# A change to a kernel

A Trainium2 kernel in raw Bass. Each change is traced through the code before it is run; then its result is given, and at the end why.

## The inputs

From the reference program:

~~~python
D_MODEL = 2048
BATCH = 1
SEQ = 256
DEPTH = 1
CHUNK = 64
D_MIX = D_MODEL
D_LRU = D_MIX // 2
N_LRU_HEADS = 8
LRU_HEAD_DIM = D_LRU // N_LRU_HEADS
D_SC = D_MIX - D_LRU
N_SC_GROUPS = 16
SC_GROUP_DIM = D_SC // N_SC_GROUPS
LRU_CONV_W = 4
SC_CONV_W = 3
RG_C = 8.0
D_FF = 5632
EPS = 1e-6
D_IN = 2 * D_LRU + 3 * D_SC
kernel_name = "hybrid_rglru_shortconv_macaron_block"
_drawn_inputs = setup_inputs
def setup_inputs(seed: int = 0) -> dict:
    key = jax.random.key(seed)
    ks = jax.random.split(key, 32)
    f32 = jnp.float32
    def nrm(k, shape, fan_in):
        return jax.random.normal(k, shape, f32) * (fan_in ** -0.5)
    def gain(k, shape):
        return 1.0 + 0.05 * jax.random.normal(k, shape, f32)
    L = DEPTH
    u = jax.random.uniform(ks[20], (L, D_LRU), f32, 0.9, 0.999)
    a0 = u ** (1.0 / RG_C)
    lam = jnp.log(a0) - jnp.log1p(-a0)
    return {
        "x": jax.random.normal(ks[0], (BATCH, SEQ, D_MODEL), f32),
        "ffn1_pre_g": gain(ks[1], (L, D_MODEL)),
        "ffn1_w_gate": nrm(ks[2], (L, D_MODEL, D_FF), D_MODEL),
        "ffn1_w_up": nrm(ks[3], (L, D_MODEL, D_FF), D_MODEL),
        "ffn1_w_down": nrm(ks[4], (L, D_FF, D_MODEL), D_FF),
        "ffn1_post_g": gain(ks[5], (L, D_MODEL)),
        "mix_pre_g": gain(ks[6], (L, D_MODEL)),
        "w_in": nrm(ks[7], (L, D_MODEL, D_IN), D_MODEL),
        "lru_conv_w": nrm(ks[8], (L, LRU_CONV_W, D_LRU), LRU_CONV_W),
        "lru_conv_b": 0.01 * jax.random.normal(ks[9], (L, D_LRU), f32),
        "lru_w_r": nrm(ks[10], (L, N_LRU_HEADS, LRU_HEAD_DIM, LRU_HEAD_DIM), LRU_HEAD_DIM),
        "lru_b_r": 0.01 * jax.random.normal(ks[11], (L, N_LRU_HEADS, LRU_HEAD_DIM), f32),
        "lru_w_i": nrm(ks[12], (L, N_LRU_HEADS, LRU_HEAD_DIM, LRU_HEAD_DIM), LRU_HEAD_DIM),
        "lru_b_i": 0.01 * jax.random.normal(ks[13], (L, N_LRU_HEADS, LRU_HEAD_DIM), f32),
        "lru_lambda": lam,
        "sc_conv_w": nrm(ks[14], (L, SC_CONV_W, D_SC), SC_CONV_W),
        "w_out": nrm(ks[15], (L, D_MIX, D_MODEL), D_MIX),
        "mix_post_g": gain(ks[16], (L, D_MODEL)),
        "ffn2_pre_g": gain(ks[17], (L, D_MODEL)),
        "ffn2_w_gate": nrm(ks[18], (L, D_MODEL, D_FF), D_MODEL),
        "ffn2_w_up": nrm(ks[19], (L, D_MODEL, D_FF), D_MODEL),
        "ffn2_w_down": nrm(ks[21], (L, D_FF, D_MODEL), D_FF),
        "ffn2_post_g": gain(ks[22], (L, D_MODEL)),
    }
def setup_inputs(seed=0):
    import zlib
    import numpy as np
    out = dict(_drawn_inputs(seed))
    spreads = {}
    factors = {'lru_conv_b': 3.309, 'lru_b_r': 64.0, 'lru_b_i': 52.549, 'ffn2_post_g': 3.577}
    for name, (base, spread) in spreads.items():
        noise = np.random.default_rng([zlib.crc32(name.encode()), seed]).standard_normal(out[name].shape)
        drawn = base * np.exp(spread * noise) if base else spread * noise
        out[name] = __import__('jax').numpy.asarray(drawn.astype(out[name].dtype))
    for name, factor in factors.items():
        out[name] = (out[name] * factor).astype(out[name].dtype)
    return out
~~~

## The kernel

This version passes the check below. Parts that the changes do not touch are left out, as marked.

~~~python
import concourse.bass as bass
from concourse import mybir
from contextlib import ExitStack
P = 128
TOK = 2
W = 512
GK = 2
SLOTS = 4
EPS = 1e-6
def hybrid_block_kernel(nc, x, f1_pre, f1_wg, f1_wu, f1_wd, f1_post, mix_pre, w_in, conv_w, conv_b,
                        w_r, b_r, w_i, b_i, lam, sc_w, w_out, mix_post, f2_pre, f2_wg, f2_wu, f2_wd,
                        f2_post, out):
    f32, f32r = mybir.dt.float32, mybir.dt.float32r
    ALU, ACT, AX = mybir.AluOpType, mybir.ActivationFunctionType, mybir.AxisListType
    ds = bass.ds
    D, F = f1_wg.shape[1], f1_wg.shape[2]
# ... lines 17 to 20 left out
    T = TOK * P
    KD, KF = D // P, F // P
    MC = W // P
    NC = D // W
    FC = F // W
    JC = DL // W
    GP, GF = KD // GK, KF // GK
# ... lines 28 to 36 left out
    before, uses, last_use, count = [], [], [None] * SLOTS, [0] * SLOTS
# ... lines 38 to 42 left out
    class Place:
        def __init__(self, g0, it=0, stride=0):
            self.g0, self.it, self.stride = g0, it, stride
        def slot(self, j):
            return slots[self.g0 + j]
        def count(self, j):
            return self.it * self.stride + (self.g0 + j + 1)
        def first(self, j):
            return before[self.g0 + j] is None
        def freed(self, j):
            return self.it * self.stride + (before[self.g0 + j] + 1)
        def loaded(self, j):
            g = self.g0 + j
            per = 16 * (uses[g + self.stride] - uses[g]) if self.stride else 0
            return self.it * per + 16 * uses[g]
# ... lines 58 to 71 stand in the diff
    FORM[0, "D2"] = n_forms
# ... lines 73 to 82 stand in the diff
    for k in range(SLOTS, GF - 2, 2):
        KK += [k + 1, k]
    DS = tuple(g for g, k in enumerate(KK) if k % 2 == 0 and (SLOTS + 2 if g < GF else SLOTS) <= k < GF - 2)
    ND, NF_D = len(DS), (GF - 2 - SLOTS) // 2
    N1, N5, N6, N7, N2, N4, N3, N8 = range(8)
    S1, S2, S4, D1 = range(4)
# ... lines 89 to 95 stand in the diff
    w_in_v, w_out_v = rows(w_in), rows(w_out)
    x_v, out_v = rows(x), rows(out)
    keep = nc.dram_tensor("resid_keep", [P, TOK, D], f32, kind="Internal").ap()
    ctx = ExitStack()
    with ctx:
        def sb(name, shape, dt=f32):
            return ctx.enter_context(nc.sbuf_tensor(name, shape, dt))
        def sem(name):
            return ctx.enter_context(nc.semaphore(name))
        ring_at = (nc.sbuf_base + 31) // 32 * 32
        raw = sb("raw", [P, SLOTS, GK, W])
        w_hi = sb("w_hi", [P, SLOTS, GK, W], f32r)
# ... lines 108 to 129 left out
        first = (nc.sbuf_base + 31) // 32 * 32
# ... lines 131 to 143 left out
        xf32, _ = at("xf32", [P, n_forms, 2, P], 0)
        x32, _ = at("x32", [P, KD, T], o)
        tsum, _ = at("tsum", [P, 2, 3, W], o)
# ... lines 147 to 153 left out
        u_raw = [over(f"u_raw{n}", [P, 2, 4, W], f32, a) for n, a in enumerate((ring_at, resid_at))]
# ... lines 155 to 176 left out
        D_FORMS = (slice(0, NF_D - 1), slice(NF_D - 1, NF_D))
# ... lines 178 to 183 left out
        def unit(ring_of, p):
            return ring_of[p % 4 // 2][:, p % 2]
# ... lines 186 to 214 left out
        def part(t):
            return slice(t * P, t * P + P)
# ... lines 217 to 257 left out
        y_ready = sem("y_ready")
        y_hi = sem("y_hi")
# ... lines 260 to 267 stand in the diff
        sums_done = sem("sums_done")
        t_hi_done, t_lo_done = sem("t_hi_done"), sem("t_lo_done")
# ... lines 270 to 276 left out
        form_sum, form_hi, form_lo = sem("form_sum"), sem("form_hi"), sem("form_lo")
# ... lines 278 to 287 left out
        rest_ready = sem("rest_ready")
        rest_added = sem("rest_added")
# ... lines 290 to 296 stand in the diff
        def pair_sem(f, g):
            return (ds_count(f, g) - 1) % 2
# ... lines 299 to 301 left out
            return NU * f + p + 1
        def ds_count(f, p):
# ... lines 304 to 322 stand in the diff
            3 * KD + HEADS * n for n in (0, TAPS_A, TAPS_A + 1, TAPS_A + 2, TAPS_A + 3, TAPS_A + 4))
        HI_FIRST = ("split:0 hi:0 split:1 hi:1 split:2 split:3 hi:2 hi:3 split:4 hi:4 split:5 hi:5 "
# ... lines 325 to 347 left out
        def _(sync):
# ... lines 349 to 353 left out
            def load_gain(g, first=0, end=D):
                sync.dma_start(gpost[:, first:end], g[:, first:end].broadcast_to([P, end - first])).then_inc(gpost_in, 16)
# ... lines 356 to 369 left out
            def ffn(f):
                up, down = starts[f"up{f + 1}"], starts[f"down{f + 1}"]
                w_gate, w_up, w_down = ffn_w[f]
                for j in range(GP):
                    load_chunk(Place(up), w_gate, 0, [j])
# ... lines 375 to 379 left out
                for j in range(GP):
                    load_chunk(Place(up + GP), w_up, 0, [j])
                    if f == 1 and j == 3:
# ... lines 383 to 391 stand in the diff
                        sync.wait_ge(unit_used, unit_count(f, (0, HALVES - 1), 4 + g))
                    else:
# ... lines 394 to 397 left out
                    k, b = GK * KK[g], d_raw[d_place(g)]
                    if g in DS:
                        sync.dma_start(b[:, B12], w_down[:, k + 1, first + W:first + 2 * W]
# ... lines 401 to 404 left out
                    else:
                        sync.dma_start(b.rearrange("p (k n) c -> p k (n c)", k=GK),
                                       w_down[:, k:k + GK, first:first + 2 * W]).then_inc(d_full[g % 4], 16)
# ... lines 408 to 421 left out
            def load_half(f, w, q):
                it, c = q
                for p in range(GP):
                    if q[1] == 0 and p < 4:
                        old = Place(starts[f"up{f + 1}"])
                        if p < 2:
                            sync.wait_ge(lo_ready, old.count(2 * GP - 3 + 2 * p))
                        elif p == 2:
                            sync.wait_ge(blk_sq, NBLK * (2 * f + 1))
                            if f:
                                sync.wait_ge(resid_kept, 16)
# ... lines 433 to 447 stand in the diff
                        sync.dma_start(raw_u[:, B21:B22 + 1].rearrange("p n c -> p (n c)"),
                                       w[:, GK * p, cols(0, 2)]).then_inc(unit_raw[p % 4], 16)
                        sync.dma_start(raw_u[:, B11], w[:, GK * p + 1, cols(0, 1)]).then_inc(unit_raw[p % 4], 16)
                    else:
                        sync.dma_start(raw_u.rearrange("p (k n) c -> p k (n c)", k=GK),
                                       w[:, GK * p:GK * p + GK, cols(0, 2)]).then_inc(unit_raw[p % 4], 16)
            X_LOADS = ((0, 1), (2,), (3,), (4, 5, 6, 7), (), (), (), ())
            ffn(0)
            for q, (kind, jc) in enumerate(Z):
# ... lines 457 to 473 left out
        def _(pool):
# ... lines 475 to 495 left out
            def forms(f):
                for k, (t, c) in enumerate(BLOCKS):
                    pool.wait_ge(blk_lo, NBLK * 2 * f + k + 1)
                    tiles = slice(MC * c, MC * c + MC)
                    pool.tensor_tensor(x32[:, tiles, part(t)], xT_hi[:, tiles, part(t)].bitcast(f32),
                                       xT_lo[:, tiles, part(t)].bitcast(f32), ALU.add).then_inc(x32_done, 1)
                pool.wait_ge(x32_done, NBLK * (f + 1))
                def form(name, p):
                    return xf32[:, FORM[p, name]:FORM_END:6, 1]
                def tile(p, k, t):
                    return x32[:, 2 * p + k:KD:4, part(t)]
                base = NF * f
                pool.tensor_tensor(form("D1", 0), tile(0, 1, 0), tile(0, 1, 1), ALU.subtract).then_inc(form_sum, 1)
                pool.tensor_tensor(xf32[:, FORM[0, "D2"], 1], x32[:, 0, part(0)], x32[:, 0, part(1)], ALU.subtract
                                   ).then_inc(form_sum, 1)
                pool.tensor_tensor(form("D1", 1), tile(1, 1, 0), tile(1, 1, 1), ALU.subtract).then_inc(form_sum, 1)
                pool.tensor_tensor(form("D2", 1), tile(1, 0, 0), tile(1, 0, 1), ALU.subtract).then_inc(form_sum, 1)
                pool.tensor_tensor(form("S1", 0), tile(0, 1, 1), tile(0, 0, 1), ALU.add).then_inc(form_sum, 1)
                pool.wait_ge(form_sum, base + 5)
# ... lines 515 to 529 stand in the diff
                    pool.wait_ge(d_b12[n], d_pairs(f, g))
                    pool.dma_start(d_raw[d_place(g)][:, B12], ffn_w[f][2][:, GK * KK[g] + 1, first:first + W],
                                   accum_op=ALU.add).then_inc(d_pair[n], 16)
# ... lines 533 to 549 left out
        def _(act):
# ... lines 551 to 590 left out
            def hand_over(r):
                pl = Place(starts[PHASE[r]])
                act.wait_ge(cst_ready, min(r, 1) + 1)
                for what, n in order(HI_FIRST if r == 0 else HI):
                    if what == "split":
                        split(pl, n)
                    elif what == "hi":
# ... lines 598 to 600 left out
            def hidden_copy(f, r, src, first, t):
                act.wait_ge(hid_xp, r)
                tiles = slice(first, first + MC) if isinstance(first, int) else ds(first, MC)
                sc.copy(hT32[:, tiles, part(t)], bank(src).rearrange("p (m q) -> p m q", q=P)).then_inc(hT_out, 1)
            def pair_copy(f, q, n, src=XB):
                t, k = n // 2, n % 2
                it, c = q
                i = c // 2 - 1
# ... lines 609 to 615 stand in the diff
                    act.wait_ge(form_sum, NF * f + n + 1)
                    sc.copy(xf[:, FORMS[n], 0], xf32[:, FORMS[n], 1]).then_inc(form_hi, 1)
            FORMS_AT = {GP + 5: (0, 1), GP + 6: (2,), GP + 7: (3,)}
            def first_chunks(f):
                pl = Place(starts[f"up{f + 1}"])
                for j in range(GP, 2 * GP):
# ... lines 622 to 627 left out
                    form_hi_of(f, *FORMS_AT.get(j, ()))
                half_hi(f, (0, 0), 0)
                form_hi_of(f, 4, 5, 6)
# ... lines 631 to 635 left out
            def half_hi(f, q, p):
                act.wait_ge(unit_raw[p % 4], raw_count(f, q, p))
# ... lines 638 to 651 stand in the diff
                act.wait_ge(bank_done, lin(q, 5, 5 * HALVES * f + 1))
                if c == 0:
                    act.wait_ge(hid_done, TOK * (f + 1))
                elif c % 2 == 0:
                    act.wait_ge(pair_hid, lin(q, 1, TOK * PAIRS * f))
                else:
                    act.wait_ge(hid_xp, lin(q, TOK, ROUNDS * f))
                sc.copy(product(q, 0), bank(M1)).then_inc(m1_out, 1)
            def half_copy(f, q, n):
                if q[1] == 0 and n < TOK:
                    hidden_copy(f, ROUNDS * f + n + 1, XB, 0, n)
                elif q[1] and q[1] % 2 == 0:
                    pair_copy(f, q, n)
            def gate_silu(f, q):
                if q[1] % 2:
                    act.wait_ge(evac, lin(q, EVAC, EVAC * HALVES * f))
# ... lines 668 to 670 left out
            def half_steps(f, q, last=False):
                after = (q[0], q[1] + 1)
# ... lines 673 to 681 stand in the diff
                half_copy(f, q, 1)
                sums_hi(f, q, 6)
                half_hi(f, q, 7)
                half_copy(f, q, 2)
                if last:
                    act.wait_ge(unit_used, unit_count(f, q, 2))
                    hidden_hi(f, 0)
                    hidden_hi(f, 1)
                    m1_copy(f, q)
                else:
                    half_hi(f, after, 0)
                    m1_copy(f, q)
                    sums_hi(f, after, 0)
                    half_hi(f, after, 1)
                half_copy(f, q, 3)
# ... lines 697 to 701 left out
            def summed_chunks(g0, n_groups, hook):
                with act.Fori(0, NC - 1) as it:
                    pl = Place(g0 + n_groups, it, n_groups)
                    for j in range(n_groups):
                        if j == hook:
                            act.wait_ge(w_used, pl.count(-1))
                            for t in range(TOK):
                                bank_square(it, t)
                        split(pl, j)
            def ffn(f):
                up, down = starts[f"up{f + 1}"], starts[f"down{f + 1}"]
# ... lines 713 to 721 stand in the diff
                act.wait_ge(unit_used, unit_count(f, (0, HALVES - 1), 6))
                hidden_hi(f, 2)
                down_hi(f, 2)
                act.wait_ge(unit_used, unit_count(f, (0, HALVES - 1), 7))
                hidden_hi(f, 3)
                down_hi(f, 3)
                for n in range(2 * TOK):
                    pair_copy(f, (0, HALVES), n, M5 + n)
# ... lines 730 to 816 left out
            def gates(jc, what, ms):
# ... lines 818 to 832 left out
                if what == "root":
                    act.wait_ge(tanh_done, MC * (jc + 1))
# ... lines 835 to 844 left out
            def mixer_steps(q, j):
# ... lines 846 to 853 left out
                if (q, j) in Y_PART:
                    n = Y_PART[q, j]
                    act.wait_ge(y_ready, n + 1)
                    sc.copy(hT_hi[:, MC * n:MC * n + MC, :], yy[:]).then_inc(y_hi, 1)
# ... lines 858 to 871 left out
        def _(dve):
# ... lines 873 to 895 left out
            def update(d, n, t, c):
# ... lines 897 to 902 left out
                ve.scalar_tensor_tensor(out=resid[:, t, columns(c)], in0=bank(2 * c + t),
                                        scalar=rstd[:, 0, t:t + 1], in1=resid[:, t, columns(c)],
                                        op0=ALU.mult, op1=ALU.add).then_inc(resid_new, 1)
# ... lines 906 to 932 left out
            def pre_norm(r):
# ... lines 934 to 936 left out
                ve.tensor_scalar(mean[:, 1, :], tot[:, 1, :], 1 / D, EPS, ALU.mult, ALU.add).then_inc(mean_pre, 1)
# ... lines 938 to 943 left out
            def pair_hidden(f, q, t):
                dve.wait_ge(act_ready, lin(q, 1, TOK * PAIRS * f + t))
                dve.wait_ge(evac, lin(q, EVAC, EVAC * (HALVES * f + 1)))
                ve.scalar_tensor_tensor(out=half(q)[t][:], in0=half(q)[t][:], scalar=rstd[:, 1, t:t + 1],
                                        in1=half((0, 0))[t][:], op0=ALU.mult, op1=ALU.mult).then_inc(pair_hid, 1)
            def hidden_lo(f, b):
                dve.wait_ge(hT_hi_done, FC * f + b + 1)
                if b >= 2:
                    dve.wait_ge(d_form, 8 * f + (8 if b >= FC - 2 else 4))
                tiles = slice(MC * b, MC * b + MC)
                ve.tensor_tensor(hT_lo[:, tiles], hT32[:, tiles], hT_hi[:, tiles].bitcast(f32), ALU.subtract
                                 ).then_inc(hT_lo_done, 1)
# ... lines 956 to 962 stand in the diff
            FORMS_AT = {GP + 5: (0, 1), GP + 6: (2,), GP + 7: (3,)}
            def first_chunks(f):
                pl = Place(starts[f"up{f + 1}"])
                for j in range(GP, 2 * GP):
# ... lines 967 to 970 left out
                    split(pl, j)
                    form_lo_of(f, *FORMS_AT.get(j, ()))
# ... lines 973 to 996 stand in the diff
                base, banks = EVAC * HALVES * f, 5 * HALVES * f
                for j in js:
                    if j == 0:
                        dve.wait_ge(m1_out, lin(q, 1, HALVES * f + 1))
                        dve.wait_ge(bank_done, lin(q, 5, banks + 2))
# ... lines 1002 to 1008 stand in the diff
                        ins = ve.tensor_tensor(e[0], bank(M2), e[0], ALU.add)
                    elif j == 3:
                        dve.wait_ge(evac, lin(q, EVAC, base + 2))
                        ins = ve.tensor_tensor(e[1], bank(M3), e[1], ALU.subtract)
                    elif j == 4:
                        dve.wait_ge(bank_done, lin(q, 5, banks + 5))
                        ins = ve.tensor_tensor(e[3], bank(M5), e[2], ALU.subtract)
                    elif j == 5:
                        dve.wait_ge(evac, lin(q, EVAC, base + 4))
                        ins = ve.tensor_tensor(e[1], bank(M5), e[1], ALU.add)
                    else:
                        dve.wait_ge(evac, lin(q, EVAC, base + 5))
                        dve.wait_ge(unit_used, unit_count(f, q, GP - 1))
                        ins = ve.tensor_tensor(e[2], bank(M4), e[2], ALU.add)
                    ins.then_inc(evac, 1)
            def half_steps(f, q):
                it, c = q
                prev, after = (it, c - 1), (it, c + 1)
                if c:
                    bank_sums(f, prev, range(EVAC))
                else:
                    hidden(f)
                half_lo(f, q, 1)
                half_sums(f, q, 2)
                if c and c % 2 == 0:
# ... lines 1034 to 1046 stand in the diff
                half_lo(f, q, 7)
                if c < HALVES - 1:
                    seven_first(f, after)
            def seven_first(f, q):
                half_sums(f, q, 0)
                half_lo(f, q, 0)
                sums_lo(f, q, 0)
            def summed_chunks(d, g0, n_groups, hook):
                with dve.Fori(0, NC - 1) as it:
                    for j in range(n_groups):
                        if j == hook:
                            for t in range(TOK):
                                gain_bank(d, it, t)
                        split(Place(g0 + n_groups, it, n_groups), j)
            def ffn(f):
# ... lines 1062 to 1064 left out
                half_lo(f, (0, 0), 0)
                form_lo_of(f, 4, 5, 6)
# ... lines 1067 to 1075 stand in the diff
                down_lo(f, 0)
                bank_sums(f, last, range(2))
# ... lines 1078 to 1133 left out
            def down_form(f, n, late=False):
                units = D_FORMS[late]
# ... lines 1136 to 1140 left out
                if n == S1:
                    if late:
                        dve.wait_ge(hT_out, ROUNDS * (f + 1))
                    else:
                        dve.wait_ge(unit_used, unit_count(f, (0, HALVES - 1), GP - 1))
# ... lines 1146 to 1161 left out
            def down_lo(f, p):
# ... lines 1163 to 1166 left out
                ve.tensor_tensor(d_lo[n][:], d_raw[n][:], d_hi[n][:].bitcast(f32), ALU.subtract).then_inc(d_lo_done, 1)
            def down_sums(f, p):
# ... lines 1169 to 1175 left out
                ve.tensor_tensor(dsum[:, U2], b[:, B12], b[:, B22], ALU.subtract).then_inc(d_sums, 1)
                dve.wait_ge(d_sums, 2 * ds_count(f, p) - 1)
                ve.tensor_tensor(dsum[:, V4:V3 + 1], b[:, B21:B11 + 1:2], dsum[:, U2:U2 + 1].broadcast_to([P, 2, W]),
                                 ALU.subtract).then_inc(d_sums, 1)
            def down_sums_lo(f, p):
                dve.wait_ge(dsum_hi_done, ds_count(f, p))
                ve.tensor_tensor(dsum_lo[:], dsum[:], dsum_hi[:].bitcast(f32), ALU.subtract).then_inc(dsum_lo_done, 1)
            def down_rest(f, pair):
# ... lines 1184 to 1189 left out
                ve.tensor_tensor(n12, total(N6), n11, ALU.add).then_inc(rest_ready, 1)
                dve.wait_ge(n7_done, 2 * f + pair + 1)
                dve.wait_ge(rest_ready, done + 1)
                ve.tensor_tensor(n21, n12, total(N7), ALU.subtract).then_inc(rest_ready, 1)
                ve.tensor_tensor(n12, total(N5), n12, ALU.subtract).then_inc(rest_ready, 1)
                dve.wait_ge(rest_ready, done + 2)
                ve.tensor_tensor(n22, total(N5), n21, ALU.subtract).then_inc(rest_ready, 1)
# ... lines 1197 to 1252 left out
            def lru_conv(jc, m):
                hd = jc * MC + m
                dve.wait_ge(z_taken, 2 * Z.index(("lru", jc)) + 2)
                if jc:
                    dve.wait_ge(head_mm, MC * jc)
                conv(xc, m, 0, TAPS_A, CONV_W + hd, cst[:, CONV_B + hd:CONV_B + hd + 1], xc_ready)
            def lru(jc, what):
                if what == "ix":
                    dve.wait_ge(head_sig, jc * MC + MC)
# ... lines 1262 to 1294 left out
            def short_conv(jc, m):
                ft = jc * MC + m
                dve.wait_ge(z_taken, 2 * Z.index(("x", jc)) + 2)
# ... lines 1298 to 1306 left out
            def mixer_steps(q, j):
# ... lines 1308 to 1317 left out
                if (q, j) in Y_PART:
                    n = Y_PART[q, j]
                    dve.wait_ge(y_hi, n + 1)
                    ve.tensor_tensor(hT_lo[:, MC * n:MC * n + MC, :], yy[:],
                                     hT_hi[:, MC * n:MC * n + MC, :].bitcast(f32), ALU.subtract).then_inc(y_lo, 1)
# ... lines 1323 to 1343 left out
        def _(pe):
# ... lines 1345 to 1422 left out
            def pair_transpose(f, q, n, dst):
                t, k = n // 2, n % 2
                pe.wait_ge(pair_hid, lin(q, 1, TOK * PAIRS * f + t - 1))
                if dst == XB:
                    pe.wait_ge(hT_out, lin(q, TOK, ROUNDS * f + n - TOK))
# ... lines 1428 to 1434 left out
            def half_unit(f, q, p):
                c = q[1]
                a12, a22, a11, a21 = ((xT_hi[:, 2 * p + k, part(t)], xT_lo[:, 2 * p + k, part(t)])
                                      for k in range(2) for t in range(2))
                def form(name):
                    n = FORM[p, name]
                    return xf[:, n, 0], xf[:, n, 1]
                def raw_of(b):
                    return unit(u_hi, p)[:, b], unit(u_lo, p)[:, b]
                def plain(m, x1, b1, x2, b2):
                    three(bank(m), x1, *raw_of(b1), c == 0 and p == 0, False)
                    return three(bank(m), x2, *raw_of(b2), False, p == GP - 1)
# ... lines 1447 to 1452 stand in the diff
                    if end:
                        last.then_inc(bank_done, 1)
                    last = plain(M2, a11, B11, a12, B21)
                    if end:
                        last.then_inc(bank_done, 1)
                    last = plain(M5, a21, B12, a22, B22)
                    if end:
                        last.then_inc(bank_done, 1)
# ... lines 1461 to 1471 stand in the diff
                    if emptied:
                        pe.wait_ge(m1_out, lin(q, 1, HALVES * f))
                    last = three(bank(M1), a11, *raw_of(B11), first, end)
                    if end:
                        last.then_inc(bank_done, 1)
                def m5():
                    if emptied:
                        pe.wait_ge(evac, lin(q, EVAC, done + 6))
                    three(bank(M5), form("S1"), *raw_of(B12), emptied, False).then_inc(pair_used, 1)
# ... lines 1481 to 1484 left out
                if emptied:
                    pe.wait_ge(evac, lin(q, EVAC, done + 3))
                three(bank(M2), a12, *raw_of(B21), emptied, False)
                if emptied:
                    pe.wait_ge(evac, lin(q, EVAC, done + 4))
                three(bank(M3), form("S4"), *raw_of(B22), emptied, False)
                if emptied:
                    m5()
# ... lines 1493 to 1499 stand in the diff
                if emptied:
                    pe.wait_ge(evac, lin(q, EVAC, done + 7))
# ... lines 1502 to 1504 left out
                last = three(bank(M7), form("D1"), *sum_of(V3), first, end)
                last.then_inc(unit_used, 1)
            def half_steps(f, q):
                c = q[1]
                for p in range(GP):
                    half_unit(f, q, p)
                    if c == 0 and p in (3, 4):
                        hidden_transpose(f, p - 3)
                    if c and c % 2 == 0 and 3 <= p < 3 + 2 * TOK:
                        pair_transpose(f, q, p - 3, XB)
            def ffn(f):
# ... lines 1516 to 1520 left out
                for j in range(GP):
                    group(Place(up + GP), j, xT_hi, xT_lo, j, GP, (bank(2), bank(3)))
# ... lines 1523 to 1531 stand in the diff
                pe.wait_ge(evac, EVAC * (HALVES * (f + 1) - 1) + 2)
                pe.wait_ge(hT_out, ROUNDS * (f + 1) - 2 * TOK)
                for g in range(GF):
                    if g % 2 == 0:
                        pe.wait_ge(hT_lo_done, FC * f + g // 2 + 1)
                    down_unit(f, g)
                    if g == 1:
                        for n in range(2 * TOK):
                            pair_transpose(f, (0, HALVES), n, M5 + n)
# ... lines 1541 to 1544 left out
            def down_unit(f, g):
# ... lines 1546 to 1564 left out
                first, end = g in (DS[0], GF + 3), g in (DS[ND - NF_D - 1], DS[-1])
# ... lines 1566 to 1665 left out
def kernel(**inputs):
# ... lines 1667 to 1672 left out
    for name in _INS:
        a = _np.ascontiguousarray(inputs[name])
        arrays[f"in_{name}"] = a
        args.append(nc.dram_tensor(f"in_{name}", a.shape, _mybir.dt.from_np(a.dtype), kind="ExternalInput").ap())
    shape = tuple(inputs["x"].shape)
    args.append(nc.dram_tensor("out_0", shape, _mybir.dt.float32, kind="ExternalOutput").ap())
# ... lines 1679 to 1681 left out
~~~

## The check

Each version is built for the chip and then run in the instruction-level simulator with its race detector on. The run must end, and the outputs must be finite and agree with the reference within bounds. A version can fail by a data race, a semaphore race, a deadlock, NaN or inf, wrong values, a read of memory that it has not written, or a refusal by the build. The simulator fills memory that was never written with NaN and refuses most reads of bytes that still belong to an earlier tile.

## Change 1, to the kernel above

~~~diff
--- before.py
+++ after.py
@@ -58,14 +58,18 @@
     PAIRS = (FC - 1) // 2
     HALVES = 2 * PAIRS
     UNITS = HALVES * GP
-    SEVEN = (0, 2, 4, 6)
-    NS = len(SEVEN)
+    TURN = 4
+    SEVEN = [(2, 4, 6)] + [(0, 2, 3, 4, 6) if c % 2 else (0, 2, 4, 6) for c in range(1, HALVES)]
+    LAST_SEVEN = SEVEN[0][-1]
+    first_seven = [sum(len(x) for x in SEVEN[:c]) for c in range(HALVES + 1)]
+    NS = first_seven[HALVES]
+    turn_sevens = first_seven[1 + TURN] - first_seven[1]
     B21, B22, B11, B12 = range(4)
     U2, V4, V3 = range(3)
     M1, M6, M7, XB, M5, M4, M2, M3 = range(8)
     FORM, n_forms = {}, 0
     for p in range(GP):
-        for name in (("D1", "S1", "S2", "S4") if p in SEVEN else ("D2", "D1")):
+        for name in (("D1", "S1", "S2", "S4") if p % 2 == 0 else ("D2", "D1")):
             FORM[p, name] = n_forms
             n_forms += 1
     FORM_END = n_forms
@@ -73,10 +77,14 @@
     n_forms += 1
     FORMS = [slice(FORM[p, name], FORM_END, 6) for p, name in ((0, "D1"), (1, "D1"), (1, "D2"), (0, "S1"), (0, "S2"), (0, "S4"))]
     FORMS.insert(1, slice(FORM[0, "D2"], n_forms))
+    for name in ("S1", "S2", "S4"):
+        FORM[3, name] = n_forms
+        n_forms += 1
+        FORMS.append(slice(FORM[3, name], n_forms))
     NF = len(FORMS)
     ROUNDS = TOK + 2 * TOK * PAIRS
     EVAC = 7
-    assert FC == 2 * PAIRS + 1 and SEVEN == (0, 2, 4, 6) and NS % 2 == 0
+    assert FC == 2 * PAIRS + 1 and HALVES == 2 + 2 * TURN and NS % 2 == turn_sevens % 2 == 0
     DU = GF - SLOTS
     NU = GF + DU
     KK = list(range(GF)) + [GF - 2, GF - 1]
@@ -89,7 +97,7 @@
     assert GF == 22 and NC == 4 and len(KK) == NU and NF_D == 8 and DS[-1] == NU - 1
     def lin(q, a, b):
         it, c = q
-        return a * c + b if isinstance(it, int) else it * (2 * a) + (a * c + b)
+        return a * c + b if isinstance(it, int) else it * (TURN * a) + (a * c + b)
     def rows(w):
         return w[0].rearrange("(k p) n -> p k n", p=P)
     ffn_w = {0: (rows(f1_wg), rows(f1_wu), rows(f1_wd)), 1: (rows(f2_wg), rows(f2_wu), rows(f2_wd))}
@@ -260,8 +268,8 @@
         y_lo = sem("y_lo")
         stored = sem("stored")
         unit_raw = [sem(f"unit_raw{n}") for n in range(4)]
-        pair_raw = [sem(f"pair_raw{n}") for n in range(2)]
-        pair_sum = [sem(f"pair_sum{n}") for n in range(2)]
+        pair_raw = {p: sem(f"pair_raw{p}") for p in SEVEN[1]}
+        pair_sum = {p: sem(f"pair_sum{p}") for p in SEVEN[1]}
         pair_used = sem("pair_used")
         unit_hi, unit_lo = sem("unit_hi"), sem("unit_lo")
         unit_used = sem("unit_used")
@@ -290,7 +298,7 @@
         kept_out = sem("kept_out")
         pair_done = sem("pair_done")
         def seven(q, p):
-            return p in SEVEN and (q[1] > 0 or p > 0)
+            return p in SEVEN[q[1]]
         def d_loaded(f, p):
             loads = [32 if g in DS else 16 for g in range(p % 4, NU, 4)]
             return f * sum(loads) + sum(loads[:p // 4 + 1])
@@ -304,19 +312,30 @@
             return ND * f + DS.index(p) + 1
         def unit_count(f, q, p):
             return lin(q, GP, UNITS * f + p + 1)
-        def seven_count(f, q, n):
-            return lin(q, NS, NS * HALVES * f + n + 1 - (f + 1))
-        def sums_count(f, q, n):
-            return lin(q, 2 * NS, 2 * (NS * HALVES * f + n + 1 - (f + 1)))
+        def turns(q, a, b):
+            it, c = q
+            return b if isinstance(it, int) else it * a + b
+        def seven_place(q, p):
+            return first_seven[q[1]] + SEVEN[q[1]].index(p)
+        def seven_count(f, q, p):
+            return turns(q, turn_sevens, NS * f + seven_place(q, p) + 1)
+        def sums_count(f, q, p, back=0):
+            return turns(q, 2 * turn_sevens, 2 * (NS * f + seven_place(q, p) + 1) - back)
+        def seven_sem(q, p):
+            return seven_place(q, p) % 2
+        def pair_count(f, q, p):
+            units = [p in SEVEN[c] for c in range(HALVES)]
+            return turns(q, 16 * sum(units[1:1 + TURN]), 16 * (sum(units) * f + sum(units[:q[1] + 1])))
+        def raw_loads(c, p):
+            return [32 if r in SEVEN[c] else 16 for r in range(p % 4, p + 1, 4)]
         def raw_count(f, q, p):
-            per = 32 if p in SEVEN else 16
-            return lin(q, 2 * per, per * (UNITS // 4 * f + p // 4 + 1) - (16 * (f + 1) if p % 4 == 0 else 0))
-        def pair_count(f, q, n):
-            return lin(q, 32, 16 * (NS // 2 * HALVES * f + n // 2 + 1 - (0 if n % 2 else f + 1)))
-        def seven_used(f, q, n, back):
-            n -= back
-            q = (q[0], q[1] + n // NS)
-            return unit_count(f, q, SEVEN[n % NS])
+            halves = [sum(raw_loads(c, p % 4 + 4)) for c in range(HALVES)]
+            return turns(q, sum(halves[1:1 + TURN]),
+                         sum(halves) * f + sum(halves[:q[1]]) + sum(raw_loads(q[1], p)))
+        def two_back(f, q, p):
+            n = seven_place(q, p) - 2
+            c = max(c for c in range(HALVES) if first_seven[c] <= n)
+            return unit_count(f, (q[0], c), SEVEN[c][n - first_seven[c]])
         BLOCKS = [(0, 0), (0, 1), (1, 0), (1, 1), (0, 2), (0, 3), (1, 2), (1, 3)]
         NBLK = len(BLOCKS)
         CONV_W, CONV_B, B_R, B_I, LAM, SC_W = (
@@ -383,9 +402,9 @@
                         sync.wait_ge(resid_new, 2 * NBLK)
                         sync.dma_start(keep, resid[:]).then_inc(resid_kept, 16)
                 load_half(f, w_gate, (0, 0))
-                with sync.Fori(0, PAIRS - 1) as it:
-                    load_half(f, w_up, (it, 1))
-                    load_half(f, w_gate, (it, 2))
+                with sync.Fori(0, (HALVES - 2) // TURN) as it:
+                    for c in range(1, 1 + TURN):
+                        load_half(f, (w_gate, w_up)[c % 2], (it, c))
                 load_half(f, w_up, (0, HALVES - 1))
                 for g in range(NU):
                     if g < 4:
@@ -433,15 +452,15 @@
                     first = W + 2 * W * (c // 2)
                     def cols(b, n):
                         return (slice(first + b * W, first + b * W + n * W) if isinstance(it, int)
-                                else ds(it * (2 * W) + (first + b * W), n * W))
+                                else ds(it * (TURN * W) + (first + b * W), n * W))
                     raw_u = unit(u_raw, p)
                     if seven(q, p):
-                        n = SEVEN.index(p)
-                        if q[1] or n > 2:
-                            sync.wait_ge(pair_used, seven_count(f, q, n - 2))
-                        elif n == 2:
-                            sync.wait_ge(unit_used, unit_count(f, q, 0))
-                        sync.dma_start(raw_u[:, B12], w[:, GK * p + 1, cols(1, 1)]).then_inc(pair_raw[n % 2], 16)
+                        old, r = ((it, c), p - 4) if p >= 4 else ((it, c - 1), p + 4)
+                        if old[1] >= 0 and seven(old, r):
+                            sync.wait_ge(pair_used, seven_count(f, old, r))
+                        elif old[1] >= 0:
+                            sync.wait_ge(unit_used, unit_count(f, old, r))
+                        sync.dma_start(raw_u[:, B12], w[:, GK * p + 1, cols(1, 1)]).then_inc(pair_raw[p], 16)
                     if q[1] or p >= 4:
                         sync.wait_ge(unit_used, unit_count(f, q, p - 4))
                     if seven(q, p):
@@ -515,15 +534,20 @@
                 pool.tensor_tensor(form("S2", 0), form("S1", 0), tile(0, 1, 0), ALU.subtract).then_inc(form_sum, 1)
                 pool.wait_ge(form_sum, base + 6)
                 pool.tensor_tensor(form("S4", 0), tile(0, 0, 0), form("S2", 0), ALU.subtract).then_inc(form_sum, 1)
+                def one(name):
+                    return xf32[:, FORM[3, name], 1]
+                pool.tensor_tensor(one("S1"), x32[:, 7, part(1)], x32[:, 6, part(1)], ALU.add).then_inc(form_sum, 1)
+                pool.wait_ge(form_sum, base + 8)
+                pool.tensor_tensor(one("S2"), one("S1"), x32[:, 7, part(0)], ALU.subtract).then_inc(form_sum, 1)
+                pool.wait_ge(form_sum, base + 9)
+                pool.tensor_tensor(one("S4"), x32[:, 6, part(0)], one("S2"), ALU.subtract).then_inc(form_sum, 1)
             def pair_sums(f):
                 for q in range(HALVES):
-                    for n, p in enumerate(SEVEN):
-                        if not seven((0, q), p):
-                            continue
+                    for p in SEVEN[q]:
                         first = W + 2 * W * (q // 2)
-                        pool.wait_ge(pair_raw[n % 2], pair_count(f, (0, q), n))
+                        pool.wait_ge(pair_raw[p], pair_count(f, (0, q), p))
                         pool.dma_start(unit(u_raw, p)[:, B12], ffn_w[f][q % 2][:, GK * p + 1, first:first + W],
-                                       accum_op=ALU.add).then_inc(pair_sum[n % 2], 16)
+                                       accum_op=ALU.add).then_inc(pair_sum[p], 16)
             def down_pairs(f):
                 for g in DS:
                     n, first = pair_sem(f, g), 2 * W * (g // GF)
@@ -609,7 +633,7 @@
                 r = ROUNDS * f + TOK + 2 * TOK * i + n + 1
                 first = MC * (1 + 2 * i + k)
                 if not isinstance(it, int):
-                    r, first = it * (2 * TOK) + r, it * (2 * MC) + first
+                    r, first = it * (TURN * TOK) + r, it * (TURN * MC) + first
                 hidden_copy(f, r, src, first, t)
             def form_hi_of(f, *ns):
                 for n in ns:
@@ -638,14 +662,13 @@
                 if q[1] == 0 and p < 2:
                     act.wait_ge(w_used, Place(starts[f"up{f + 1}"]).count(2 * GP - 3 + 2 * p))
                 if seven(q, p):
-                    act.wait_ge(pair_sum[SEVEN.index(p) % 2], pair_count(f, q, SEVEN.index(p)))
+                    act.wait_ge(pair_sum[p], pair_count(f, q, p))
                 sc.copy(unit(u_hi, p), unit(u_raw, p)).then_inc(unit_hi, 1)
             def sums_hi(f, q, p):
-                n = SEVEN.index(p)
-                if q[1] or n > 2:
-                    act.wait_ge(unit_used, seven_used(f, q, n, 2))
-                act.wait_ge(sums_done, sums_count(f, q, n))
-                u = (q[1] * NS + n) % 2
+                u = seven_sem(q, p)
+                if seven_place(q, p) > 1:
+                    act.wait_ge(unit_used, two_back(f, q, p))
+                act.wait_ge(sums_done, sums_count(f, q, p))
                 sc.copy(t_hi[u][:], tsum[:, u]).then_inc(t_hi_done, 1)
             def m1_copy(f, q):
                 it, c = q
@@ -673,9 +696,13 @@
                 half_hi(f, q, 2)
                 sums_hi(f, q, 2)
                 half_hi(f, q, 3)
+                if seven(q, 3):
+                    sums_hi(f, q, 3)
                 half_hi(f, q, 4)
                 sums_hi(f, q, 4)
                 half_hi(f, q, 5)
+                if q[1] == 0:
+                    form_hi_of(f, 7, 8, 9)
                 half_copy(f, q, 0)
                 half_hi(f, q, 6)
                 gate_silu(f, q)
@@ -713,9 +740,9 @@
                 hand_over(2 * f)
                 first_chunks(f)
                 half_steps(f, (0, 0))
-                with act.Fori(0, PAIRS - 1) as it:
-                    half_steps(f, (it, 1))
-                    half_steps(f, (it, 2))
+                with act.Fori(0, (HALVES - 2) // TURN) as it:
+                    for c in range(1, 1 + TURN):
+                        half_steps(f, (it, c))
                 half_steps(f, (0, HALVES - 1), True)
                 down_hi(f, 0)
                 down_hi(f, 1)
@@ -956,7 +983,7 @@
             def form_lo_of(f, *ns):
                 for n in ns:
                     dve.wait_ge(form_hi, NF * f + n + 1)
-                    if n in (4, 5):
+                    if n in (4, 5, 7, 8):
                         dve.wait_ge(form_sum, NF * f + n + 2)
                     ve.tensor_tensor(xf[:, FORMS[n], 1], xf32[:, FORMS[n], 1], xf[:, FORMS[n], 0].bitcast(f32),
                                      ALU.subtract).then_inc(form_lo, 1)
@@ -973,24 +1000,25 @@
             def half_lo(f, q, p):
                 dve.wait_ge(unit_hi, unit_count(f, q, p))
                 if seven(q, p):
-                    dve.wait_ge(sums_done, sums_count(f, q, SEVEN.index(p)))
+                    dve.wait_ge(sums_done, sums_count(f, q, p))
                 ve.tensor_tensor(unit(u_lo, p), unit(u_raw, p), unit(u_hi, p).bitcast(f32), ALU.subtract
                                  ).then_inc(unit_lo, 1)
             def half_sums(f, q, p):
-                n = SEVEN.index(p)
+                n = seven_sem(q, p)
                 dve.wait_ge(unit_raw[p % 4], raw_count(f, q, p))
-                dve.wait_ge(pair_sum[n % 2], pair_count(f, q, n))
-                if q[1] or n >= 2:
-                    dve.wait_ge(unit_used, seven_used(f, q, n, 2))
-                b, u = unit(u_raw, p), tsum[:, (q[1] * NS + n) % 2]
+                dve.wait_ge(pair_sum[p], pair_count(f, q, p))
+                if seven_place(q, p) > 1:
+                    dve.wait_ge(unit_used, two_back(f, q, p))
+                elif seven_place(q, p) == 1:
+                    dve.wait_ge(form_sum, NF * (f + 1))
+                b, u = unit(u_raw, p), tsum[:, n]
                 ve.tensor_tensor(u[:, U2], b[:, B12], b[:, B22], ALU.subtract).then_inc(sums_done, 1)
-                dve.wait_ge(sums_done, lin(q, 2 * NS, 2 * (NS * HALVES * f + n - (f + 1)) + 1))
+                dve.wait_ge(sums_done, sums_count(f, q, p, 1))
                 ve.tensor_tensor(u[:, V4:V3 + 1], b[:, B21:B11 + 1:2], u[:, U2:U2 + 1].broadcast_to([P, 2, W]),
                                  ALU.subtract).then_inc(sums_done, 1)
             def sums_lo(f, q, p):
-                n = SEVEN.index(p)
-                u = (q[1] * NS + n) % 2
-                dve.wait_ge(t_hi_done, seven_count(f, q, n))
+                u = seven_sem(q, p)
+                dve.wait_ge(t_hi_done, seven_count(f, q, p))
                 ve.tensor_tensor(t_lo[:, u], tsum[:, u], t_hi[u][:].bitcast(f32), ALU.subtract).then_inc(t_lo_done, 1)
             def bank_sums(f, q, js):
                 e = [product(q, b) for b in range(4)]
@@ -1002,7 +1030,7 @@
                         ins = ve.tensor_tensor(e[1], bank(M6), e[0], ALU.add)
                     elif j == 1:
                         dve.wait_ge(evac, lin(q, EVAC, base + 1))
-                        dve.wait_ge(unit_used, unit_count(f, q, SEVEN[-1]))
+                        dve.wait_ge(unit_used, unit_count(f, q, LAST_SEVEN))
                         ins = ve.tensor_tensor(e[2], e[1], bank(M7), ALU.subtract)
                     elif j == 2:
                         dve.wait_ge(bank_done, lin(q, 5, banks + 4))
@@ -1034,13 +1062,19 @@
                     pair_hidden(f, prev, 0)
                 half_lo(f, q, 2)
                 sums_lo(f, q, 2)
+                if seven(q, 3):
+                    half_sums(f, q, 3)
                 half_lo(f, q, 3)
+                if seven(q, 3):
+                    sums_lo(f, q, 3)
                 half_sums(f, q, 4)
                 if c and c % 2 == 0:
                     pair_hidden(f, prev, 1)
                 half_lo(f, q, 4)
                 sums_lo(f, q, 4)
                 half_lo(f, q, 5)
+                if c == 0:
+                    form_lo_of(f, 7, 8, 9)
                 half_sums(f, q, 6)
                 half_lo(f, q, 6)
                 sums_lo(f, q, 6)
@@ -1067,9 +1101,9 @@
                 half_steps(f, (0, 0))
                 if f == 0:
                     softplus("end")
-                with dve.Fori(0, PAIRS - 1) as it:
-                    half_steps(f, (it, 1))
-                    half_steps(f, (it, 2))
+                with dve.Fori(0, (HALVES - 2) // TURN) as it:
+                    for c in range(1, 1 + TURN):
+                        half_steps(f, (it, c))
                 last = (0, HALVES - 1)
                 half_steps(f, last)
                 hidden_lo(f, 0)
@@ -1447,6 +1481,8 @@
                 pe.wait_ge(unit_lo, unit_count(f, q, p))
                 if c == 0 and p < 3:
                     pe.wait_ge(form_lo, NF * f + (2, 4, 7)[p])
+                elif c == 1 and p == 3:
+                    pe.wait_ge(form_lo, NF * (f + 1))
                 if not seven(q, p):
                     end = p == GP - 1
                     last = plain(M3, form("D1"), B12, form("D2"), B22)
@@ -1461,11 +1497,10 @@
                     last = plain(M4, a21, B11, a22, B21)
                     last.then_inc(unit_used, 1)
                     return
-                n = SEVEN.index(p)
-                first, end = n == (0 if c else 1), n == NS - 1
+                first, end = p == SEVEN[c][0], p == SEVEN[c][-1]
                 emptied = first and c > 0
                 done = EVAC * (HALVES * f - 1)
-                u = (c * NS + n) % 2
+                u = seven_sem(q, p)
                 def sum_of(b):
                     return t_hi[u][:, b], t_lo[:, u, b]
                 def m1():
@@ -1493,7 +1528,7 @@
                 if first and c == 0:
                     pe.wait_ge(silu_done, TOK * (f + 1))
                     m1()
-                pe.wait_ge(t_lo_done, seven_count(f, q, n))
+                pe.wait_ge(t_lo_done, seven_count(f, q, p))
                 last = three(bank(M6), form("S2"), *sum_of(U2), first, end)
                 if end:
                     last.then_inc(bank_done, 1)
@@ -1523,9 +1558,9 @@
                 if f == 0:
                     pe.wait_ge(cst_ready, 2)
                 half_steps(f, (0, 0))
-                with pe.Fori(0, PAIRS - 1) as it:
-                    half_steps(f, (it, 1))
-                    half_steps(f, (it, 2))
+                with pe.Fori(0, (HALVES - 2) // TURN) as it:
+                    for c in range(1, 1 + TURN):
+                        half_steps(f, (it, c))
                 last = (0, HALVES - 1)
                 half_steps(f, last)
                 pe.wait_ge(m1_out, HALVES * (f + 1))
~~~

### Trace

1. Hunks in order.
- Constants: `TURN = 4`, per-half `SEVEN`, `first_seven`, `NS`, `turn_sevens`, `LAST_SEVEN`.
- Forms: three single slots for unit 3, `NF`, `n_forms`, the sizes of `xf32` and what follows it.
- `lin`: stride `TURN * a`.
- Semaphores: `pair_raw`, `pair_sum` keyed by unit.
- Count helpers: `seven_count`, `sums_count`, `pair_count`, `raw_count`, `two_back`.
- Sync: loop of four halves, column stride, wait before the B12 load.
- Pool: three more sums; `pair_sums` over `SEVEN[q]`.
- ACT, DVE: unit 3's sums, forms 7 to 9, new loops, a `form_sum` wait.
- PE: `form_lo` wait at c 1, p 3; `first`/`end` from `SEVEN[c]`.

2. Constants. FC = 11, PAIRS = 5, HALVES = 10, GP = 8. Half 0 has (2,4,6), odd halves five units, even halves four. `first_seven` = 0,3,8,12,17,21,26,30,35,39,44. NS = 44; `turn_sevens` = 21-3 = 18. The assert 10 == 2+8 holds and both totals are even. `(HALVES - 2) // TURN` = 2 trips cover halves 1 to 8, then half 9 is separate.

3. Forms. The regular forms fill slots 0 to 23, D2 of unit 0 is 24, and the new ones are 25, 26, 27. FORMS has entries 7, 8, 9, so NF = 10. Slice `slice(FORM[0, "D2"], n_forms)` is built while n_forms is 25, so it stays 24:25. Does unit 3 own a D1 for M7? `FORM[3,"D1"]` exists and is tile 7 at t 0 minus t 1, the same formula as for even units. S1 = x7(t1)+x6(t1), S2 = S1-x7(t0), S4 = x6(t0)-S2 match the general forms with 2p = 6. Shapes are all [P,128], SBUF only, legal for Pool. The RAW waits `base + 8` and `base + 9` name the 8th and 9th increments. This closes.

4. Do low parts overwrite a sum still being read? `form_lo_of` writes `xf32[...,1]`'s place. Entry 7 waits form_sum ≥ base+9, when S2 has read S1; entry 8 waits base+10, when S4 has read S2. Entry 9 has no later reader. Closed by `if n in (4, 5, 7, 8)`.

5. `x32` and `tsum` both start at `o`. x32 tile is 256*4 = 1024 B; tsum half is 3*512*4 = 6144 B. tsum[0] covers tiles 0 to 5, tsum[1] covers 6 to 11. Could the new sums read tiles 6 and 7 after DVE overwrote them? The first seven unit (half 0, p 2) has place 0 and writes tsum[0] only. By then DVE has passed `form_lo_of(f, 4, 5, 6)`, hence form_sum ≥ base+7, and the first seven sums are done. Place 1 (p 4) writes tsum[1] and waits `form_sum, NF * (f + 1)`, all ten. The 6144 B boundary is exact, so no new sum loses its input. Closed.
The removed wait on unit 0 at p 4 is still implied: `unit_raw[0]` for unit 4 rises only after Sync waited unit_used for unit 0.

6. `turns` and seven counts over the trips. Trip 0, c 1, p 0: place 3, count 4. Trip 1, c 1 (half 5): 18+4 = 22, and first_seven[5]+1 = 22. c 4 looks ahead to (it,5): place 21, count 22 at it 0, and at it 1 18+22 = 40; half 9 directly gives 39+1 = 40. Parities: 3, 21 and 39 are all odd, so buffer 1 agrees. `two_back` at (it,1), p 0: n = 1, half 0, unit 4; at it 1, unit 4 of half 4, the next-to-last seven unit there too. At p 2: n = 2, unit 6. At p 3: unit 0; p 4: unit 2; p 6: unit 3. At (it,5), p 0: n = 19, first_seven[4] = 17, unit 4 of half 4. All are right.

7. `raw_count`. On `unit_raw[3]` an odd half gives 32+16 = 48, an even half 32; a turn gives 160. Half 0 gives 32. At c 1, p 3: 32+32 = 64; at it 1 (half 5): 160+64 = 224, while 32+48+32+48+32+32 = 224. `pair_count` for p 3: 16 at half 1, 32 per turn; half 5 is the third use, 32+16 = 48. Right.

8. Load addresses. c 1..4 give first = W, 3W, 3W, 5W; the stride 4W puts half 5 at 5W and half 8 at 9W, equal to W+2W*(q//2). `(w_gate, w_up)[c % 2]` gives up on odd halves, and Pool uses `ffn_w[f][q % 2]` with the same columns. Closed.

9. Does B12 of a ring slot get overwritten early? Slot of p 3 was last unit 7 of the previous half, not seven, so Sync waits its unit_used; PE's use implies unit_lo, hence both raw readers are done. For p 0 the old unit is 4 of the previous half: at (1,1) count 18+2 = 20, and place 19 of half 4 gives 20. pair_used is raised by m5, the reader of B12, behind `pe.wait_ge(unit_lo...)`. In half 0, p 4 waits unit 0 by unit_used and p 6 waits unit 2 by pair_used. The accumulate waits `pair_raw[p]`, its own semaphore, at the full 16, the count the Trainium skill's DMA page requires before data is landed. Each p has one DMA of each kind in flight, so no increment of another transfer can meet the wait.

10. Deadlock in odd halves? DVE runs sums_lo 2, half_sums 3, half_lo 3, sums_lo 3, half_sums 4. ACT runs hi 2, sums_hi 2, hi 3, sums_hi 3, hi 4. half_sums 3 needs unit 0 finished; PE needs for it only t_lo/u_lo 0 from `seven_first`, `m1_copy` of the previous half and its bank_sums, all ahead. half_sums 4 needs unit 2, whose low parts precede it; half_sums 6 needs unit 3, likewise. half_lo 3 needs hi 3, which waits only loads and pair_sum. No cycle.
In half 0, ACT's forms 7..9 follow hi 5 and wait Pool alone; DVE follows half_lo 5 and waits them; PE's c 1, p 3 wait of form_lo = NF*(f+1) comes later. For c 1 at trip 1 it is already met. No cycle.

11. tsum, t_hi and t_lo reuse: half_sums waits two_back's unit_used, which stands after PE read t_lo and t_hi of that buffer, so ACT and DVE reads of the old tsum are past. ACT has its own two_back wait. Closed.

12. `lin` and hidden copies. c 4 has i = 1: r adds 4, first adds 2*MC; stride TURN*TOK = 8 rounds and TURN*MC = 16 tiles per two pairs agree. m1_copy at c 3 waits hid_xp 6 = 2+4; pair_hid at c 4 is 4. The lines behind `half(q)` and `product` are left out.

13. PE banks. Unit 3 as seven is neither first nor end, so it adds to M1, M6, M7 between p 2 and p 4 and gives no bank_done; M2 to M5 still end at p 7. bank_done stays 5 a half and LAST_SEVEN is 6. The `first` flag is at p 2 in half 0 and p 0 later, as before.

14. Space: n_forms goes 25 to 28, 3 KiB a partition per form buffer. The layout lines and the limit are left out, so the total cannot be formed. Six more semaphores are added; the full tally is left out.

15. No fault follows from the printed lines. The riskiest access is Pool's new reads of x32 tiles 6 and 7 beside tsum[1], closed by `dve.wait_ge(form_sum, NF * (f + 1))`. What stays open is the unseen layout with 3 KiB more. The forecast is a pass.

Verdict before the run: it passes the check (chance of passing: 80 in 100).

### Result

The version passed the check. It also gave the right result on a Trainium2 chip.

## Why change 1 passed

A near version failed with a semaphore race:

~~~text
SemaphoreRace: SP (I-240) increments semaphore 164:pair_raw1 from 32 to 48 and is not ordered after Pool (I-1741)'s wait for it >= 32, which can be met by SP (I-188) (incremented it to 32) and also by this update: on hardware the wait may pass after either.
~~~

From that version to this one (the hunks that bear on the fault; 2 others are left out):

~~~diff
--- before.py
+++ after.py
@@ -269,6 +269,6 @@
         stored = sem("stored")
         unit_raw = [sem(f"unit_raw{n}") for n in range(4)]
-        pair_raw = [sem(f"pair_raw{n}") for n in range(2)]
-        pair_sum = [sem(f"pair_sum{n}") for n in range(2)]
+        pair_raw = {p: sem(f"pair_raw{p}") for p in SEVEN[1]}
+        pair_sum = {p: sem(f"pair_sum{p}") for p in SEVEN[1]}
         pair_used = sem("pair_used")
         unit_hi, unit_lo = sem("unit_hi"), sem("unit_lo")
@@ -325,5 +325,6 @@
             return seven_place(q, p) % 2
         def pair_count(f, q, p):
-            return turns(q, 8 * turn_sevens, 16 * (NS // 2 * f + seven_place(q, p) // 2 + 1))
+            units = [p in SEVEN[c] for c in range(HALVES)]
+            return turns(q, 16 * sum(units[1:1 + TURN]), 16 * (sum(units) * f + sum(units[:q[1] + 1])))
         def raw_loads(c, p):
             return [32 if r in SEVEN[c] else 16 for r in range(p % 4, p + 1, 4)]
@@ -460,5 +461,5 @@
                         elif old[1] >= 0:
                             sync.wait_ge(unit_used, unit_count(f, old, r))
-                        sync.dma_start(raw_u[:, B12], w[:, GK * p + 1, cols(1, 1)]).then_inc(pair_raw[seven_sem(q, p)], 16)
+                        sync.dma_start(raw_u[:, B12], w[:, GK * p + 1, cols(1, 1)]).then_inc(pair_raw[p], 16)
                     if q[1] or p >= 4:
                         sync.wait_ge(unit_used, unit_count(f, q, p - 4))
@@ -545,8 +546,7 @@
                     for p in SEVEN[q]:
                         first = W + 2 * W * (q // 2)
-                        n = seven_sem((0, q), p)
-                        pool.wait_ge(pair_raw[n], pair_count(f, (0, q), p))
+                        pool.wait_ge(pair_raw[p], pair_count(f, (0, q), p))
                         pool.dma_start(unit(u_raw, p)[:, B12], ffn_w[f][q % 2][:, GK * p + 1, first:first + W],
-                                       accum_op=ALU.add).then_inc(pair_sum[n], 16)
+                                       accum_op=ALU.add).then_inc(pair_sum[p], 16)
             def down_pairs(f):
                 for g in DS:
~~~

The delicate place is the completion count of the B12 loads. The diff replaces Sync's wait on the use of the seven unit two places back by a wait on the ring slot's former unit, `p - 4`. The old wait kept two alternating semaphores safe: the load that raised one again came only after PE had used the data of its previous load.

The near version kept `pair_raw[seven_sem(q, p)]`. Places 1, 3 and 5 (half 0 unit 4, half 1 units 0 and 3) give `pair_raw1` the values 16, 32 and 48. The message names that step, "from 32 to 48", against Pool's wait for >= 32. Unit 3's load waits only for unit 7 of half 0, which does not depend on Pool's wait for half 1 unit 0. That I-188 and I-240 are these two loads is likely.

Here `pair_raw = {p: sem(f"pair_raw{p}") for p in SEVEN[1]}` parts them. The next load of a unit waits for a slot that PE uses after that unit's previous use: unit 0 waits for unit 4 of the half before. That use needs `unit_hi`, which ACT raises after `pair_sum[p]`, so Pool's wait has passed. The rule is in the message; the Trainium skill's DMA page asks the same, one semaphore per in-flight slot.

The trace in hindsight. The forecast was right. Step 9 decided it: "its own semaphore", with the slot waits checked. Its words "one DMA of each kind in flight" are true, but the chain to a unit's next load was only half written: unit 4 of half 1 waits for unit 0 of half 1, which PE runs after unit 4 of half 0. Step 15 ranked the `x32` reads above this place; the near run shows the semaphores were the nearer risk. The pass settles step 14's doubts on space and semaphore tally, and the left-out lines behind `half(q)` and `product` in step 12.

To carry over. When a change loosens the wait before a load that raises a shared semaphore, check that each further increment of that semaphore is still ordered after the wait for the previous count or after the increments which that wait counted, or give each in-flight slot its own semaphore.
